# A change to a kernel

A Trainium2 kernel in raw Bass. Each change is traced through the code before it is run; then its result is given, and at the end why.

## The inputs

From the reference program:

~~~python
D_MODEL = 1024
BATCH = 1
SEQ = 512
DEPTH = 1
CHUNK = 64
EPS = 1e-6
POOL_WINDOWS = (2, 4, 8, 16)
POOL_WIDTH = D_MODEL
POOL_GROUP = POOL_WIDTH // len(POOL_WINDOWS)
LRU_WIDTH = D_MODEL
LRU_BLOCKS = 16
LRU_BLOCK = LRU_WIDTH // LRU_BLOCKS
CONV_WIDTH = 4
LRU_C = 8.0
SB_HEADS = 8
SB_HEAD_DIM = 128
SB_WIDTH = SB_HEADS * SB_HEAD_DIM
Q_BLOCK = 128
N_BRANCH = 3
IN_COLS = POOL_WIDTH + LRU_WIDTH + 3 * SB_WIDTH + N_BRANCH * D_MODEL
D_FF = ((8 * D_MODEL + 3 * 256 - 1) // (3 * 256)) * 256
DEPTH_2 = 2
HEAD_DIM = 64
MOBA_HEADS = 8
MOBA_BLOCK = 256
MOBA_TOPK = 3
MOBA_QCHUNK = 16
DIFF_HEADS = 4
DIFF_HEAD_DIM = 64
DIL_HEADS = 8
DIL_CONFIGS = ((128, 1), (512, 4), (2048, 16))
DIL_BLOCK = 128
MLA_HEADS = 4
MLA_Q_RANK = 256
MLA_KV_RANK = 128
MLA_NOPE_DIM = 128
MLA_ROPE_DIM = 64
MLA_V_DIM = 128
ROPE_THETA = 10000.0
REL_BUCKETS = 32
REL_MAX_DIST = 1024
N_BIAS_HEADS = MOBA_HEADS + DIFF_HEADS + DIL_HEADS
D_FF_2 = 2816
CONV_WIDTH_2 = 3
NEG = -1e30
def setup_inputs(seed=0):
    out = dict(first_inputs(seed))
    for name, value in second_inputs(seed + 1).items():
        if name != "x":
            out[name + "_2"] = value
    return out
def setup_inputs(seed=0):
    import zlib
    import numpy as np
    out = dict(_drawn_inputs(seed))
    spreads = {}
    factors = {'norm_mix': 3.035,
     'b_gate': 8.0,
     'b_rg': 8.0,
     'b_ig': 8.0,
     'q_norm': 8.0,
     'k_norm': 8.0,
     'norm_ffn': 3.776,
     'even_norm1_2': 4.173,
     'diff_subln_2': 5.131,
     'odd_norm1_2': 8.0,
     'mla_q_norm_2': 8.0,
     'mla_kv_norm_2': 8.0,
     'ffn_norm_2': 3.43,
     'ffn_conv_b_2': 4.972}
    for name, (base, spread) in spreads.items():
        noise = np.random.default_rng([zlib.crc32(name.encode()), seed]).standard_normal(out[name].shape)
        drawn = base * np.exp(spread * noise) if base else spread * noise
        out[name] = __import__('jax').numpy.asarray(drawn.astype(out[name].dtype))
    for name, factor in factors.items():
        out[name] = (out[name] * factor).astype(out[name].dtype)
    return out
~~~

## The kernel

This version passes the check below. Parts that the changes do not touch are left out, as marked.

~~~python
from contextlib import ExitStack
import math
import numpy as np
import concourse.bass as bass
from concourse import mybir
F32 = mybir.dt.float32
F32R = mybir.dt.float32r
ALU = mybir.AluOpType
ACT = mybir.ActivationFunctionType
AX = mybir.AxisListType
P = 128
S = 512
D = 1024
KT = D // P
NB = S // P
# ... lines 16 to 19 left out
CHUNK = KT * 2 * P
DOWN = HALF * P
NEG = -1e30
# ... lines 23 to 38 left out
STAGES = [("qk", 8, 0), ("v", 4, 0), ("mix", len(MIX), 0), ("out", 4, 0), ("ffn0", FT, 0), ("down0", 16, 1),
          ("eqk", 4, 0), ("ev", 4, 0), ("mq", 4, 0), ("eout", 4, 0), ("ffn1", FT, 0), ("down1", 16, 1),
          ("oqk", 6, 0), ("ov", 2, 0), ("mla", 2, 0), ("oout", 4, 0), ("ffn2", FT, 0), ("down2", 16, 1)]
BASE, WHERE, COUNT = {}, {}, {name: count for name, count, _ in STAGES}
_n, _in = 0, [0, 0]
for _name, _count, _kind in STAGES:
    BASE[_name], WHERE[_name] = _n, _in[_kind]
    _n, _in[_kind] = _n + _count, _in[_kind] + _count
CHUNKS = _n
MAIN, DOWNS = _in
UNITS = [(kind, n, u) for kind, pairs in (("diff", 4), ("moba", 4), ("dil", 4), ("mla", 2)) for n in range(pairs)
# ... lines 50 to 62 stand in the diff
                  ("b_ig", 8), ("lru_lambda", 8), ("qk_norm", 16), ("norm_ffn", 8), ("even_norm", 8),
                  ("odd_norm", 8), ("mla_q_norm", 2), ("mla_kv_norm", 1), ("ffn_norm", 16), ("final", 8),
                  ("ffn_b", 2 * FT), ("ffn_w", 6 * FT), ("subln", 8), ("one_scale", 16), ("even_scale", 16),
                  ("odd_scale", 12), ("subln_factor", 8), ("edge", 64), ("eps", 1)]:
# ... lines 67 to 69 left out
def program(nc, wmain, wdown, xin, cols_in, mats_in, rg_in, rope_in, onehot_in, add_in, rel_in, lam_in, out, table):
# ... lines 71 to 78 left out
    raw = place("raw", [P, 2, CHUNK])
    wh = place("w_high", [P, 2, CHUNK], F32R)
    wl = place("w_low", [P, 2, CHUNK], F32R)
    xT = place("x_residual", [P, KT, S])
    mla_qk_at = top[0]
    xh = place("x_high", [P, KT, S], F32R)
    xl = place("x_low", [P, KT, S], F32R)
    cols = place("columns", [P, NCOL])
    mats = place("matrices", [P, 8, P])
    ones, ident, negtri, negones, negmask, mask01, small_rot, pick = (mats[:, j, :] for j in range(8))
    rstd = place("rstd", [P, S])
    tmpa = place("temp_a", [P, 2, S])
    tmpb = place("temp_b", [P, 2, S])
    gs = place("gate_scaled", [P, 2, S])
# ... lines 93 to 99 left out
    qk = over("qk", [P, 16, S], 0)
# ... lines 101 to 126 left out
    yt = over("y_tokens", [P, NB, D], 24)
    tq = over("probs", [P, NB, S], 32)
    pts = over("probs_t", [P, 2, S], 36)
    qs = over("q_stage", [P, 2, S], 38)
    bt = over("bias", [P, 2, S], 40)
    rope = over("rope", [P, 2, S], 42)
    mla_qk = place("mla_qk", [P, KT, S], at=mla_qk_at)
# ... lines 134 to 152 left out
    dss = small[:, 24:40].rearrange("p (q h) -> p q h", q=NB)
# ... lines 154 to 162 left out
    with ExitStack() as ctx:
        names = {}
        def sem(name):
            if name not in names:
                names[name] = ctx.enter_context(nc.semaphore(name))
            return names[name]
        bank = [ctx.enter_context(nc.psum_tensor(f"bank{b}", [P, S], F32)) for b in range(8)]
        raw_landed = [sem("raw_landed_0"), sem("raw_landed_1")]
        high_ready, low_ready = sem("high_ready"), sem("low_ready")
# ... lines 172 to 176 left out
        class Steps:
            def __init__(self, eng, semaphore):
                self.eng, self.semaphore, self.n, self.here = eng, semaphore, 0, 0
            def __call__(self, instruction):
# ... lines 181 to 183 left out
                self.eng.wait_ge(self.semaphore, self.n)
        def repeat(eng, rounds, steps=None, per=0):
# ... lines 186 to 196 left out
        def col(name, k, n=1):
            if type(k) is int:
                return cols[:, COLS[name] + k:COLS[name] + k + n]
            return cols[:, bass.ds(k + COLS[name], n)]
        def tile(t, k, n=1):
# ... lines 202 to 207 stand in the diff
        @block.sync
        def _(sp_):
            def stream(name, count, down):
                source, width = (wdown, DOWN) if down else (wmain, CHUNK)
                n0, at = BASE[name], WHERE[name]
                def load(i, c):
# ... lines 214 to 216 left out
                    sp_.dma_start(raw[:, c, 0:width], src).then_inc(raw_landed[c], 16)
# ... lines 218 to 223 left out
            first, second = slice(0, CHUNK // 2), slice(CHUNK // 2, CHUNK)
            def load_x(n):
                sp_.dma_start(xT[:, 2 * n:2 * n + 2, :], xin[:, 2 * n:2 * n + 2, :]).then_inc(x_landed[n], 16)
            sp_.dma_start(raw[:, 0, first], wmain[0, :, first]).then_inc(begin_landed[0], 16)
# ... lines 228 to 230 left out
            sp_.dma_start(raw[:, 0, second], wmain[0, :, second]).then_inc(raw_landed[0], 16)
            load_x(2)
            load_x(3)
            sp_.dma_start(raw[:, 1, first], wmain[1, :, first]).then_inc(begin_landed[1], 16)
            sp_.dma_start(raw[:, 1, second], wmain[1, :, second]).then_inc(raw_landed[1], 16)
# ... lines 236 to 248 left out
        def _(pe):
            def products(target, stationary, moving, start=True, stop=True, arrive=None):
                n = len(stationary)
                for k, ((sh, sl), (mh, ml)) in enumerate(zip(stationary, moving)):
                    if arrive and k % arrive[2] == 0:
                        piece(arrive[0], arrive[1], k // arrive[2])
                    pe.matmul(target, sh, ml, start=start and k == 0, stop=False)
                    pe.matmul(target, sh, mh, start=False, stop=False)
                    last = pe.matmul(target, sl, mh, start=False, stop=stop and k == n - 1)
                return last
            def weights(c, j, kts=KT, width=2 * P, at=0):
                w = [slice(at + k * width + j * P, at + k * width + (j + 1) * P) for k in range(kts)]
                return [(wh[:, c, s], wl[:, c, s]) for s in w]
            def acts(h, l, first=0, kts=KT):
                return [(h[:, first + k, :], l[:, first + k, :]) for k in range(kts)]
# ... lines 264 to 278 left out
            def both_columns(c, x, read, target, ready, x_ready, at, n):
                for j in range(2):
                    pe.wait_ge(sem(read), at + j + 1)
                for k in range(KT):
# ... lines 283 to 285 left out
                    for j in range(2):
                        last = products(bank[target + j][:, :], weights(c, j)[k:k + 1], x[k:k + 1],
                                        start=k == 0, stop=k == KT - 1)
                        if k == KT - 1:
                            last.then_inc(sem(ready), 1)
            def feature_major(name, chunks, x, ready, read, free_after, x_ready, norm=None, first=0):
# ... lines 292 to 295 left out
                def tiles(i, n, c, j):
                    pe.wait_ge(sem(read), i * 4 + (2 * n + j + 1))
                    products(bank[first + 2 * c + j][:, :], weights(c, j), x,
                             arrive=None if j else (i * 2, n0 + n, 2)).then_inc(sem(ready), 1)
                both_columns(0, x, read, first, ready, x_ready, 0, n0)
                if norm:
                    norm_sum(norm)
                tiles(0, 1, 1, 0)
                tiles(0, 1, 1, 1)
                for i in repeat(pe, chunks // 2 - 1):
# ... lines 306 to 312 stand in the diff
                n0 = BASE[name]
                for i in repeat(pe, chunks // 2):
                    for c in range(2):
                        w = [(wh[:, c, k * S:(k + 1) * S], wl[:, c, k * S:(k + 1) * S]) for k in range(KT // 2)]
                        for b in range(NB):
                            if c == 0:
                                pe.wait_ge(sem(read), i * 4 + (b + 1))
                            tokens = slice(b * P, (b + 1) * P)
                            last = products(bank[b][:, :],
                                            [(h[:, tokens], l[:, tokens]) for h, l in x[4 * c:4 * c + 4]], w,
# ... lines 323 to 328 stand in the diff
                    pe.wait_ge(sem(s), v)
                if free:
                    pe.wait_ge(sem(free[0]), free[1])
                credit(read0, 2)
                credit(read1, 2)
                n0 = BASE[name]
                def part(i, n, c, x, read, x_ready=None):
                    if x_ready:
                        both_columns(c, x, read, 2 * c, ready, x_ready, at, n0 + 2 * n + c)
                        return
                    for j in range(2):
                        pe.wait_ge(sem(read), i * 2 + (at + 2 * n + j + 1))
                        products(bank[2 * c + j][:, :], weights(c, j), x,
                                 arrive=None if j else (i * 2, n0 + 2 * n + c, 2)).then_inc(sem(ready), 1)
                part(0, 0, 0, x0, read0, x0_ready)
                if norm:
                    norm_sum(norm)
                    pe.wait_ge(sem(free[0]), free[1] + 2)
# ... lines 347 to 350 left out
            def down(name, x, ready, read, free_after, x_ready, n):
# ... lines 352 to 355 left out
                def column(i, j):
                    pe.wait_ge(sem(read), i * 2 + (n * (KT + 2) + j + 1))
# ... lines 358 to 368 left out
            def last_column(chunk0, x, ready, read):
                def half(h, c, ks, **kw):
# ... lines 371 to 389 left out
                pe.wait_ge(sem(read), 2 * (KT + 2) + KT)
                half(0, 0, every, stop=False, arrive=(0, chunk0, 3))
                half(0, 1, every, start=False, arrive=(0, chunk0 + 1, 3)).then_inc(sem(ready), 1)
# ... lines 393 to 396 left out
                half(1, 1, slice(4, HALF), start=False).then_inc(sem(ready), 1)
                sums(1)
                spread(1)
            def scores(g, b):
                kind, m, u = UNITS[g]
                n = (b + 1) * P
                q = slice(b * P, n)
                if b == 0:
# ... lines 405 to 421 stand in the diff
                if 2 * g + b // 2:
                    pe.wait_ge(sem("pt_odd" if b % 2 else "pt_even"), 2 * g + b // 2)
                for k in range(b + 1):
                    last = pe.transpose(bank[4 + b % 2][:, k * P:(k + 1) * P], tq[:, b, k * P:(k + 1) * P], ident)
                last.then_inc(sem("t_ready"), 1)
            def values(g, b):
                kind, m, u = UNITS[g]
                pe.wait_ge(sem("pt_odd" if b % 2 else "pt_even"), 2 * g + b // 2 + 1)
                if b == 0 and g:
                    pe.wait_ge(sem("y_read"), g)
# ... lines 432 to 437 left out
            def attend(first, end):
# ... lines 439 to 441 left out
                for g in range(first, end):
                    for b in range(NB):
                        transposes(g, b)
                        if g + 1 < end:
                            scores(g + 1, b)
                        if (g, b) != (first, 0):
                            fill(g, b)
                        if b:
# ... lines 450 to 464 stand in the diff
                                stop=k == KT - 1)
                if k == KT - 1:
                    last.then_inc(sem("spare_ready"), 1)
            def out_product(name, half, t, k, target):
                n = 2 * half + t // 4
                if t % 4 == 0:
# ... lines 471 to 489 stand in the diff
            def mla_key(j):
                if j == 0:
                    chunk(0, BASE["mla"] + 1)
                products(spare(("uk", j)), weights(1, j, 1), [(ch[2], cl[2])]).then_inc(sem("spare_ready"), 1)
            def mla_value(b):
                tokens = slice(b * P, (b + 1) * P)
                products(spare(("uv", b)), [(ch[2][:, tokens], cl[2][:, tokens])],
                         [(wh[:, 1, 4 * P:8 * P], wl[:, 1, 4 * P:8 * P])]).then_inc(sem("spare_ready"), 1)
            def fill(g, b):
# ... lines 499 to 503 left out
                elif g == 9:
                    target = spare(("eturn", b))
                    pe.wait_ge(sem("y_token"), b + 1)
                    turn(target, 4 + b).then_inc(sem("spare_ready"), 1)
# ... lines 508 to 521 left out
                elif g == MLA:
                    target = spare(("oturn", b))
                    if b == 0:
                        pe.wait_ge(sem("y_read"), MLA)
                    turn(target, b).then_inc(sem("spare_ready"), 1)
                else:
                    t = 2 * (g - MLA - 1) + b // 2
                    first_half("oout", t, b % 2 * 2)
# ... lines 530 to 557 stand in the diff
                pe.wait_ge(sem("square_low"), t + 1)
                if t == 0:
                    pe.wait_ge(sem("exact_ready"), 2)
                for n, part in enumerate((sqh, sql)):
                    last = pe.matmul(bank[4][0:16, :], pick_r[:, 15 - t:31 - t], part[:, t % 4, :],
                                     start=t == 0 and n == 0, stop=t == 15 and n == 1)
                last.then_inc(sem("qk_sum"), 1)
            mixed = acts(xh, xl)
# ... lines 566 to 772 left out
            def ffn(n, v):
                paired(f"ffn{n}", FT, acts(xh, xl), acts(xh, xl), "f_ready", "f_scaled", "f_prod", [],
                       x0_ready=("xl_ready", KT * v), norm=v, at=n * (FT + 2),
                       free=(("out_read", "eo_read", "oo_read")[n], 10))
# ... lines 777 to 783 left out
            token_major("ev", 4, acts(xh, xl), "ev_ready", "ev_read", [("eqk_read", 12), ("token_copied", 2)])
            pe.wait_ge(sem("ev_read"), 12)
            attend(0, DIL)
            project_out("eout", "eo_ready", "eo_read", DIL, 0)
            ffn(1, 3)
            feature_major("oqk", 6, acts(xh, xl), "oqk_ready", "oqk_read", [], ("xl_ready", KT * 4), norm=4,
# ... lines 790 to 800 stand in the diff
            project_out("oout", "oo_ready", "oo_read", len(UNITS), 4)
            ffn(2, 5)
        @block.gpsimd
        def _(pool):
            def low(i, n, c, width=S):
                pool.wait_ge(high_ready, i + (n + 1))
                for p in range(PIECES):
                    part = slice(p * width, min((p + 1) * width, CHUNK if width == S else DOWN))
                    pool.tensor_tensor(wl[:, c, part], raw[:, c, part], wh[:, c, part].bitcast(F32),
                                       ALU.subtract).then_inc(low_ready, 1)
# ... lines 811 to 821 left out
                            low(i * 2, n0 + 2 * down + c, c)
            def query(g):
                kind, n, u = UNITS[g]
                half = slice(64 * u, 64 * u + 64)
# ... lines 826 to 834 stand in the diff
                    pool.wait_ge(sem("rope_staged"), 2 * n + u + 1)
                    pool.tensor_copy(qs[:, u, :], mla_qk[:, 2 * n + u, :]).then_inc(sem("q_staged"), 1)
                else:
                    first = {"moba": 0, "diff": 8, "dil": 0}[kind] + n
                    pool.tensor_copy(qs[half, u:u + 1, :], qk[half, first:first + 1, :]).then_inc(sem("q_staged"), 1)
                pool.wait_ge(sem("q_staged"), g + 1)
                if g >= 2:
                    pool.wait_ge(sem("s_read"), 4 * (g - 1))
                row = {"moba": 2 * n + u, "diff": 8 + n, "dil": 12 + 2 * n + u, "mla": MASK_ROW}[kind]
# ... lines 844 to 846 left out
                pool.dma_start(bt[:, u, :], src).then_inc(sem(f"bias_landed_{u}"), 16)
            def begin(g, lows, ready, ready_at, free, zeroed):
                pool.wait_ge(low_ready, PIECES * lows)
                pool.wait_ge(sem("d_read"), free)
                pool.wait_ge(sem(ready), ready_at)
                for u in range(2):
                    pool.memset(qs[64 - 64 * u:P - 64 * u, u, :], 0.0).then_inc(sem("qs_zero"), 1)
                    pool.wait_ge(sem("qs_zero"), zeroed + u + 1)
                if g == DIL:
                    for u in range(2):
                        pool.memset(gs[64 - 64 * u:P - 64 * u, u, :], 0.0).then_inc(sem("qs_zero"), 1)
# ... lines 858 to 860 left out
            for c in range(2):
                for p in range(PIECES):
                    part = slice(p * S, (p + 1) * S)
# ... lines 864 to 904 left out
        def _(act):
            step = Steps(act, sem("act_step"))
            def refill(c, n, i=0, width=CHUNK):
                if type(i) is not int:
                    act.wait_ge(raw_landed[c], i * 8 + 16 * (n // 2 + 1))
                else:
                    act.wait_ge(raw_landed[c], 16 * ((i + n) // 2 + 1))
                act.activation(wh[:, c, 0:width], raw[:, c, 0:width], ACT.Copy).then_inc(high_ready, 1)
# ... lines 913 to 944 left out
            def ffn(n, v, gain, g0):
# ... lines 946 to 948 left out
                for i in repeat(act, FT // 2):
# ... lines 950 to 964 left out
                    for j in range(2):
                        act.wait_ge(sem("f_prod"), i * 2 + (n * (FT + 2) + j + 3))
                        act.activation(tile(ah, i * 2 + j), tmpb[:, j, :], ACT.Copy).then_inc(sem("f_high"), 1)
# ... lines 968 to 974 left out
            def last_deviations():
                act.preload_act_table(ACT.Sqrt)
                act.wait_ge(sem("square_added"), KT * 6 - 2)
                for h, tokens in enumerate(token_halves):
# ... lines 979 to 982 left out
                    act.activation(last_std[:, 2 * h:2 * h + 2], bank[3][:, 2 * h:2 * h + 2], ACT.Sqrt,
                                   bias=col("eps", 0), scale=1.0 / D).then_inc(sem("std_ready"), 1)
            def exponent(g, b):
                u, n = UNITS[g][2], (b + 1) * P
                act.wait_ge(sem("s_read"), 4 * g + b + 1)
                act.activation(tq[:, b, 0:n], tq[:, b, 0:n], ACT.Exp, bias=nm[:, u, b:b + 1], scale=-1.0,
                               accum_out=rs[:, u, b:b + 1]).then_inc(sem("p_ready"), 1)
            def copy_even(g, b):
                act.wait_ge(sem("t_ready"), 4 * g + b + 1)
                if 4 * g + b >= 2:
# ... lines 993 to 1001 stand in the diff
                    exponent(first, b)
                for g in range(first, end):
                    for b in range(NB):
                        if b % 2 == 0:
# ... lines 1006 to 1043 stand in the diff
                        mla_copy(("uq", 3 + at // 2), qk[:, 11 + at // 2, :], scale=192 ** -0.5)
                    elif at in (8, 10, 12, 14):
                        mla_copy(("uq", at // 2 - 4), mla_qk[:, at // 2 - 4, :], scale=192 ** -0.5)
                    elif 15 <= at < 19:
                        mla_copy(("uk", at - 15), mla_qk[:, at - 11, :])
                    elif 19 <= at < 23:
                        mla_copy(("uv", at - 19), vt[:, at - 19, S:2 * S])
            def project_out(name, ready, read, v, gain, g0, turned):
# ... lines 1052 to 1060 stand in the diff
                act.wait_ge(sem(ready), KT)
                refill(1, BASE[name] + 5)
            def begin(c):
                act.wait_ge(begin_landed[c], 16)
                act.activation(wh[:, c, 0:CHUNK // 2], raw[:, c, 0:CHUNK // 2], ACT.Copy).then_inc(sem("begin_high"), 1)
            def finish(c):
                act.wait_ge(raw_landed[c], 16)
                act.activation(wh[:, c, CHUNK // 2:CHUNK], raw[:, c, CHUNK // 2:CHUNK], ACT.Copy)\
                    .then_inc(high_ready, 1)
# ... lines 1070 to 1074 left out
            def squares(*tiles):
                for t in tiles:
                    act.activation(qk[:, 8 + t, :], xT[:, t, :], ACT.Square).then_inc(sem("x_square"), 1)
# ... lines 1078 to 1121 left out
                    act.wait_ge(sem("token_copied"), 1)
# ... lines 1123 to 1256 left out
            act.wait_ge(sem("oqk_read"), 16)
            for t in range(3):
                if t == 2:
                    act.wait_ge(sem("c_sum"), 1)
                act.activation(tmpb[:, t % 2, :], qk[:, 8 + t, :], ACT.Square).then_inc(sem("c_square"), 1)
# ... lines 1262 to 1273 left out
        def _(dve):
            step = Steps(dve, sem("dve_step"))
# ... lines 1276 to 1318 left out
                dve.tensor_copy(token_rstd, bank[source][:, 0:NB]).then_inc(sem("token_copied"), 1)
                dve.wait_ge(sem("token_copied"), n)
# ... lines 1321 to 1358 left out
            def ffn(n, v, gain, g0):
                inverse(v)
                for i in repeat(dve, FT // 2, step, 2 if n else 0):
# ... lines 1362 to 1365 left out
                    if n:
                        for j in range(2):
# ... lines 1368 to 1373 left out
                            dve.scalar_tensor_tensor(a[:, 2:S], gs[:, j, 0:S - 2], col("ffn_w", i * 2 + (k + j)),
                                                     a[:, 2:S], ALU.mult, ALU.add).then_inc(sem("f_conv"), 1)
# ... lines 1376 to 1380 left out
                    for j in range(2):
                        dve.wait_ge(sem("f_high"), i * 2 + (n * FT + j + 1))
                        dve.tensor_tensor(tile(al, i * 2 + j), tmpb[:, j, :], tile(ah, i * 2 + j).bitcast(F32),
                                          ALU.subtract).then_inc(sem("f_low"), 1)
                    dve.wait_ge(sem("f_low"), i * 2 + (n * FT + 2))
                residual("d_ready", "d_read", v + 1, gain, g0, n)
            def shifted(g, b):
                u, n = UNITS[g][2], (b + 1) * P
                dve.wait_ge(sem(f"bias_landed_{u}"), 16 * (g // 2 + 1))
                dve.wait_ge(sem("s_ready"), 4 * g + b + 1)
# ... lines 1391 to 1397 stand in the diff
                dve.wait_ge(sem("t_ready"), 4 * g + b + 1)
                if 4 * g + b >= 2:
                    dve.wait_ge(sem("pv_done"), 4 * g + b - 1)
                dve.tensor_copy(pts[:, 1, 0:(b + 1) * P], bank[5][:, 0:(b + 1) * P]).then_inc(sem("pt_odd"), 1)
            def blocks(t, n=P):
                return t.rearrange("p (b n) -> p b n", b=NB)
            def normalised(g):
# ... lines 1405 to 1407 left out
                if kind != "diff":
                    dh, c = (P, (4 + 2 * n + u) * P) if kind == "mla" else (64, n * P + 64 * u)
                    dve.tensor_tensor(yt[:, :, c:c + dh], blocks(bank[6][:, 0:NB * dh]),
                                      rd[:, u, :].unsqueeze(2).to_broadcast([P, NB, dh]), ALU.mult)\
                       .then_inc(sem("y_read"), 1)
                    return
                if u:
                    step(dve.tensor_scalar(rd[:, 1, :], rd[:, 1, :], nlam, None, ALU.mult))
                dve.tensor_tensor(blocks((tmpa, tmpb)[u][:, 0, :]), blocks(bank[6][:, :]),
                                  rd[:, u, :].unsqueeze(2).to_broadcast([P, NB, P]), ALU.mult)\
                   .then_inc(sem("y_read"), 1)
                if u:
                    dve.wait_ge(sem("y_read"), g + 1)
                    y, w = yt[:, :, (4 + n) * P:(5 + n) * P], blocks(tmpa[:, 1, :])
# ... lines 1422 to 1434 stand in the diff
                for g in range(first, end):
                    for b in range(NB):
                        if b % 2:
# ... lines 1438 to 1474 stand in the diff
                elif g == 8:
# ... lines 1476 to 1482 stand in the diff
                elif DIL <= g < MLA:
                    at = 4 * (g - DIL) + b
# ... lines 1485 to 1500 stand in the diff
                dve.wait_ge(sem("xh_ready"), t + 1)
                dve.scalar_tensor_tensor(xl[:, t, :], xT[:, t, :], col("norm_mix", t), xh[:, t, :].bitcast(F32),
                                         ALU.mult, ALU.subtract).then_inc(sem("xl_ready"), 1)
            for t in range(1, KT):
                dve.wait_ge(sem("x_square"), t + 1)
                step(dve.tensor_tensor(tmpb[:, 0, :], tmpb[:, 0, :] if t > 1 else qk[:, 8, :], qk[:, 8 + t, :], ALU.add))
            dve.sem_inc(sem("squares_ready"), 1)
            inverse(0)
            def lambdas():
                dve.wait_ge(inputs_landed, 4 * 16)
                for k in range(2):
                    step(dve.tensor_tensor(tmpa[:, 0, 0:64], lamb[:, 2 * k, :], lamb[:, 2 * k + 1, :], ALU.mult))
                    dve.tensor_reduce(lam2[:, k:k + 1], tmpa[:, 0, 0:64], AX.X, ALU.add).then_inc(sem("lambda_sums"), 1)
# ... lines 1514 to 1720 left out
            dve.wait_ge(sem("c_sum"), 3)
# ... lines 1722 to 1764 left out
def _constants():
    p = np.arange(P)
    upper = (p[None, :] > p[:, None]).astype(np.float32)
    rot = np.zeros((P, P), np.float32)
# ... lines 1769 to 1772 left out
    mats = np.stack([np.ones((P, P)), np.eye(P), -(p[:, None] >= p[None, :]).astype(np.float32),
                     -np.ones((P, P)), np.where(upper > 0, 0.0, NEG), upper, rot, np.tile(p == 15, (P, 1))], axis=1).astype(np.float32)
    freq = (np.float32(10000.0) ** (-np.arange(32, dtype=np.float32) / np.float32(32))).astype(np.float32)
    angle = (np.arange(S, dtype=np.float32)[None, :] * freq[:, None]).astype(np.float32)
    rope = np.stack([np.tile(np.cos(angle), (4, 1)), np.tile(np.sin(angle), (4, 1))], axis=1).astype(np.float32)
# ... lines 1778 to 1782 left out
    add = np.stack([causal] * 12 + [dilated] * 8 + [causal]).astype(np.float32)
# ... lines 1784 to 1787 left out
def _layout(x, norm_mix, w_in, b_gate, w_pool, pool_scale, conv_w, conv_b, w_rg, b_rg, w_ig, b_ig, lru_lambda,
# ... lines 1789 to 1796 left out
    uq = mla_w_uq_2[0].reshape(2 * P, 4, 192)
    uq = np.concatenate([uq[:, :, :P].reshape(2 * P, -1), uq[:, :, P:].reshape(2 * P, -1)], axis=1)
# ... lines 1799 to 1816 left out
    mats, rope, onehot, add, edge = _constants()
# ... lines 1818 to 1854 left out
~~~

## The check

Each version is built for the chip and then run in the instruction-level simulator with its race detector on. The run must end, and the outputs must be finite and agree with the reference within bounds. A version can fail by a data race, a semaphore race, a deadlock, NaN or inf, wrong values, a read of memory that it has not written, or a refusal by the build. The simulator fills memory that was never written with NaN and refuses most reads of bytes that still belong to an earlier tile.

## Change 1, to the kernel above

~~~diff
--- before.py
+++ after.py
@@ -50,13 +50,15 @@
          for u in range(2)]
 MOBA, DIL, MLA = 8, 16, 24
 SPARE = {}
-for _use in ([("mq", t) for t in range(8)] + [("eturn", t) for t in range(4)] + [("eout", t) for t in range(8)]
+for _use in ([("mq", t) for t in range(8)] + [("eturn", t) for t in range(4)] + [("eout", t) for t in range(6)]
              + [("rot", 0), ("uq", 4), ("uq", 5), ("rot", 1), ("rot", 2)] + [("uq", j) for j in range(4)]
              + [("uk", j) for j in range(4)] + [("uv", b) for b in range(4)]
-             + [("oturn", t) for t in range(4)] + [("oout", t) for t in range(8)]):
+             + [("oturn", t) for t in range(4)] + [("oout", t) for t in range(6)]):
     SPARE[_use] = len(SPARE)
-TURN_BANK = (4, 5, 7, 6)
-OUT_BANK = (2, 3, 0, 1, 4, 5, 6, 7)
+SPARE_BANK = {use: (7, 2)[n % 2] for use, n in SPARE.items()}
+SCORES = ((0, 0), (1, 0), (0, P), (3, 0))
+TURN_BANK = (3, 0, 1, 6)
+OUT_BANK = (7, 2, 3, 0, 1, 6, 4, 5)
 COLS = {}
 _at = 0
 for _name, _k in [("norm_mix", 8), ("b_gate", 24), ("pool_scale", 8), ("conv_w", 32), ("conv_b", 8), ("b_rg", 8),
@@ -202,6 +204,13 @@
             if type(k) is int:
                 return t[:, k, :]
             return t[:, bass.ds(k, 1), :].rearrange("p a s -> p (a s)")
+        def spare_bank(use):
+            return bank[SPARE_BANK[use]][:, :]
+        def spare_read(use):
+            return sem(f"spare_read_{SPARE[use] % 2}")
+        def spare_free(eng, *uses):
+            for use in uses:
+                eng.wait_ge(spare_read(use), SPARE[use] // 2 + 1)
         def cut(k, n):
             return slice(k, k + n) if type(k) is int else bass.ds(k, n)
         block = ctx.enter_context(nc.Block())
@@ -306,7 +315,7 @@
                     for c in range(2):
                         for j in range(2):
                             tiles(i, 2 + c, c, j)
-            def token_major(name, chunks, x, ready, read, free_after):
+            def token_major(name, chunks, x, ready, read, free_after, behind_first=None):
                 for s, v in free_after:
                     pe.wait_ge(sem(s), v)
                 credit(read, 4)
@@ -323,6 +332,8 @@
                                             start=c == 0, stop=c == 1, arrive=None if b else (i * 2, n0 + c, 1))
                             if c == 1 or b == NB - 1:
                                 last.then_inc(sem(ready), 1)
+                            if behind_first and c == 0 and b == 0:
+                                behind_first()
             def paired(name, chunks, x0, x1, ready, read0, read1, free_after, x0_ready=None, x1_ready=None,
                        norm=None, at=0, free=None):
                 for s, v in free_after:
@@ -405,17 +416,19 @@
                     pe.wait_ge(sem("q_staged"), g + 1)
                     if kind == "mla":
                         pe.wait_ge(sem("rope_staged"), g - MLA + 1)
-                if g:
-                    pe.wait_ge(sem("s_read"), 4 * (g - 1) + b + 1)
+                read = (4 * g - 1, 4 * g - 2, 4 * g + 1, 4 * g)[b]
+                if read > 0:
+                    pe.wait_ge(sem("s_read"), read)
+                target = bank[SCORES[b][0]][:, SCORES[b][1]:SCORES[b][1] + n]
                 if kind == "mla":
                     if g == MLA and b == 0:
-                        pe.wait_ge(sem("spare_read"), SPARE["uv", 3] + 1)
+                        spare_free(pe, ("uv", 2), ("uv", 3))
                         pe.wait_ge(sem("roped"), 3)
-                    pe.matmul(bank[b][:, 0:n], qs[:, u, q], mla_qk[:, 4 + 2 * m + u, 0:n], start=True, stop=False)
-                    last = pe.matmul(bank[b][:, 0:n], gs[:, u, q], qk[:, 11, 0:n], start=False, stop=True)
+                    pe.matmul(target, qs[:, u, q], mla_qk[:, 4 + 2 * m + u, 0:n], start=True, stop=False)
+                    last = pe.matmul(target, gs[:, u, q], qk[:, 11, 0:n], start=False, stop=True)
                 else:
                     k = {"moba": 4, "diff": 12, "dil": 4}[kind] + m
-                    last = pe.matmul(bank[b][:, 0:n], qs[:, u, q], qk[:, k, 0:n], start=True, stop=True)
+                    last = pe.matmul(target, qs[:, u, q], qk[:, k, 0:n], start=True, stop=True)
                 last.then_inc(sem("s_ready"), 1)
             def transposes(g, b):
                 pe.wait_ge(sem("p_ready"), 4 * g + b + 1)
@@ -450,15 +463,15 @@
                             values(g, b - 1)
                     values(g, NB - 1)
             def spare(use):
-                if SPARE[use]:
-                    pe.wait_ge(sem("spare_read"), SPARE[use])
-                return bank[7][:, :]
+                if SPARE[use] > 1:
+                    pe.wait_ge(spare_read(use), SPARE[use] // 2)
+                return spare_bank(use)
             def turn(target, t):
                 for b in range(NB):
                     last = pe.transpose(target[:, b * P:(b + 1) * P], yt[:, b, t * P:(t + 1) * P], ident)
                 return last
             def moba_product(t, k):
-                target = spare(("mq", t)) if k == 0 else bank[7][:, :]
+                target = spare(("mq", t)) if k == 0 else spare_bank(("mq", t))
                 if t % 2 == 0 and k % 2 == 0:
                     piece(0, BASE["mq"] + t // 2, k // 2)
                 last = products(target, weights(t // 2 % 2, t % 2)[k:k + 1], acts(xh, xl)[k:k + 1], start=k == 0,
@@ -471,19 +484,25 @@
                     piece(0, BASE[name] + n, k)
                 w = slice(k * S + t % 4 * P, k * S + (t % 4 + 1) * P)
                 h, l = YS[name, half]
-                return products(target, [(wh[:, n % 2, w], wl[:, n % 2, w])], [(h[k], l[k])], start=k == 0, stop=k == 3)
+                whole = t >= 6
+                return products(target, [(wh[:, n % 2, w], wl[:, n % 2, w])], [(h[k], l[k])],
+                                start=k == 0 and not (whole and half), stop=k == 3 and not (whole and not half))
             def first_half(name, t, k):
-                last = out_product(name, 0, t, k, spare((name, t)) if k == 0 else bank[7][:, :])
+                if t == 0:
+                    spare_free(pe, (name[0] + "turn", k))
+                last = out_product(name, 0, t, k, spare((name, t)) if k == 0 else spare_bank((name, t)))
                 if k == 3:
                     last.then_inc(sem("spare_ready"), 1)
             def rotate(n):
+                if n:
+                    spare_free(pe, ("uq", 3 + n))
                 pe.matmul(spare(("rot", n)), small_rot, qk[:, 11 + n, :], start=True, stop=True)\
                   .then_inc(sem("spare_ready"), 1)
             def mla_query(j, k):
                 if j == 4 and k == 0:
                     pe.wait_ge(sem("cl_ready"), 3)
                     chunk(0, BASE["mla"])
-                last = products(spare(("uq", j)) if k == 0 else bank[7][:, :], weights(0, j, 2, 6 * P)[k:k + 1],
+                last = products(spare(("uq", j)) if k == 0 else spare_bank(("uq", j)), weights(0, j, 2, 6 * P)[k:k + 1],
                                 [(ch[k], cl[k])], start=k == 0, stop=k == 1)
                 if k:
                     last.then_inc(sem("spare_ready"), 1)
@@ -530,28 +549,21 @@
                     first_half("oout", t, b % 2 * 2 + 1)
             def project_out(name, ready, read, units, turned):
                 first, heads = YT[name, 1], 2 if name == "eout" else 1
-                free = (("pt_even", 2 * units), ("pt_odd", 2 * units), ("spare_read", SPARE[name, 5] + 1), ("y_read", units))
+                pe.wait_ge(sem("s_read"), 4 * units)
                 for h in range(4):
                     if h == 3:
                         for t in (6, 7):
-                            pe.wait_ge(sem("s_read"), 4 * units)
+                            pe.wait_ge(sem("pt_odd" if t % 2 else "pt_even"), 2 * units)
                             for k in range(4):
-                                last = out_product(name, 0, t, k, bank[t - 6][:, :])
-                            last.then_inc(sem("spare_ready"), 1)
+                                out_product(name, 0, t, k, bank[OUT_BANK[t]][:, :])
                     pe.wait_ge(sem("y_read"), units - heads * (3 - h))
-                    pe.wait_ge(sem(free[h][0]), free[h][1])
                     turn(bank[TURN_BANK[h]], first + h).then_inc(sem("turned"), 1)
                 credit(read, 4)
-                for k in range(4):
-                    pe.wait_ge(sem("turn_read"), turned + k + 1)
-                    for t in range(4):
-                        if k == 0 and t >= 2:
-                            pe.wait_ge(sem("spare_read"), SPARE[name, 4 + t] + 1)
-                        last = out_product(name, 1, t, k, bank[OUT_BANK[t]][:, :])
-                        if k == 3:
-                            last.then_inc(sem(ready), 1)
-                for t in range(4, KT):
+                spare_free(pe, (name, 4), (name, 5))
+                for t in range(KT):
                     for k in range(4):
+                        if t == 0:
+                            pe.wait_ge(sem("turn_read"), turned + k + 1)
                         last = out_product(name, 1, t, k, bank[OUT_BANK[t]][:, :])
                     last.then_inc(sem(ready), 1)
             def qk_sum(t):
@@ -790,11 +802,13 @@
                           first=2)
             pe.wait_ge(sem("d_read"), 20)
             token_scales(4)
-            for t in range(3):
-                pe.wait_ge(sem("c_square"), t + 1)
-                pe.matmul(bank[6 + t // 2][:, :], ones, tile(tmpb, t % 2), start=t != 1,
-                          stop=t != 0).then_inc(sem("c_sum"), 1)
-            token_major("ov", 2, acts(xh, xl), "ov_ready", "ov_read", [("oqk_read", 16), ("token_copied", 3)])
+            def compressed_sums():
+                for t in range(3):
+                    pe.wait_ge(sem("c_square"), t + 1)
+                    pe.matmul(bank[6 + t // 2][:, :], ones, tmpb[:, t % 2, :], start=t != 1,
+                              stop=t != 0).then_inc(sem("c_sum"), 1)
+            token_major("ov", 2, acts(xh, xl), "ov_ready", "ov_read", [("oqk_read", 16), ("token_copied", 3)],
+                        compressed_sums)
             pe.wait_ge(sem("ov_read"), 8)
             pe.wait_ge(sem("c_var"), 2)
             attend(DIL, len(UNITS))
@@ -826,9 +840,9 @@
                 if g >= 2:
                     pool.wait_ge(sem("s_ready"), 4 * (g - 1))
                 if g == MOBA or kind == "moba" and u == 0:
-                    pool.wait_ge(sem("spare_read"), SPARE["mq", 2 * n] + 1)
+                    spare_free(pool, ("mq", 2 * n))
                 if g == MLA:
-                    pool.wait_ge(sem("spare_read"), SPARE["uq", 3] + 1)
+                    spare_free(pool, ("uq", 2), ("uq", 3))
                     pool.wait_ge(sem("roped"), 3)
                 if kind == "mla":
                     pool.tensor_copy(gs[half, u, :], qk[half, n + 12, :]).then_inc(sem("rope_staged"), 1)
@@ -993,9 +1007,14 @@
                     act.wait_ge(sem("pv_done"), 4 * g + b - 1)
                 act.activation(pts[:, 0, 0:(b + 1) * P], bank[4][:, 0:(b + 1) * P], ACT.Copy)\
                    .then_inc(sem("pt_even"), 1)
-            def spare_refill(use, c, n):
-                act.wait_ge(sem("spare_ready"), SPARE[use] + 1)
-                refill(c, n)
+            def spare_refill(use, c, n, second):
+                part = slice(CHUNK // 2, CHUNK) if second else slice(0, CHUNK // 2)
+                if not second:
+                    act.wait_ge(sem("spare_ready"), SPARE[use] + 1)
+                    act.wait_ge(raw_landed[c], 16 * (n // 2 + 1))
+                half = act.activation(wh[:, c, part], raw[:, c, part], ACT.Copy)
+                if second:
+                    half.then_inc(high_ready, 1)
             def attend(first, end):
                 act.preload_act_table(ACT.Exp)
                 for b in range(NB):
@@ -1006,38 +1025,38 @@
                             copy_even(g, b)
                         if g + 1 < end:
                             exponent(g + 1, b)
-                        spare_read(g, b)
-                        if b == 1:
-                            refilled(g)
+                        spare_out(g, b)
+                        if b % 2:
+                            refilled(g, b == 3)
                     if g == MOBA - 1:
                         act.wait_ge(sem("diff_var"), 1)
                         act.activation(dss, dss, ACT.Sqrt).then_inc(sem("diff_std"), 1)
                         act.preload_act_table(ACT.Exp)
-            def refilled(g):
+            def refilled(g, second):
                 if g in (2, 4, 6):
-                    spare_refill(("mq", g - 1), g // 2 % 2 ^ 1, BASE["mq"] + 1 + g // 2)
+                    spare_refill(("mq", g - 1), g // 2 % 2 ^ 1, BASE["mq"] + 1 + g // 2, second)
                 elif g == 9:
-                    spare_refill(("mq", 7), 1, BASE["mq"] + 5)
+                    spare_refill(("mq", 7), 1, BASE["mq"] + 5, second)
                 elif g == 14:
-                    spare_refill(("eout", 3), 0, BASE["eout"] + 2)
+                    spare_refill(("eout", 3), 0, BASE["eout"] + 2, second)
                 elif g == 20:
-                    spare_refill(("uq", 3), 0, BASE["mla"] + 2)
+                    spare_refill(("uq", 3), 0, BASE["mla"] + 2, second)
                 elif g == 22:
-                    spare_refill(("uv", 3), 1, BASE["mla"] + 3)
+                    spare_refill(("uv", 3), 1, BASE["mla"] + 3, second)
                 elif g == 27:
-                    spare_refill(("oout", 3), 0, BASE["oout"] + 2)
+                    spare_refill(("oout", 3), 0, BASE["oout"] + 2, second)
             def turn_high(name, half, t, source):
                 act.activation(YS[name, half][0][t], source, ACT.Copy,
                                scale=col("subln" if name == "eout" else "one_scale", YT[name, half] + t))\
                    .then_inc(sem("turn_high"), 1)
             def mla_copy(use, target, **kw):
                 act.wait_ge(sem("spare_ready"), SPARE[use] + 1)
-                act.activation(target, bank[7][:, :], ACT.Copy, **kw).then_inc(sem("spare_read"), 1)
-            def spare_read(g, b):
+                act.activation(target, spare_bank(use), ACT.Copy, **kw).then_inc(spare_read(use), 1)
+            def spare_out(g, b):
                 if g in (9, MLA):
                     name, use = ("eout", "eturn") if g == 9 else ("oout", "oturn")
                     act.wait_ge(sem("spare_ready"), SPARE[use, b] + 1)
-                    turn_high(name, 0, b, bank[7][:, :])
+                    turn_high(name, 0, b, spare_bank((use, b)))
                 elif DIL <= g < MLA:
                     at = 4 * (g - DIL) + b
                     if at in (2, 4):
@@ -1052,9 +1071,9 @@
                 for h in range(4):
                     act.wait_ge(sem("turned"), turned + h + 1)
                     turn_high(name, 1, h, bank[TURN_BANK[h]][:, :])
-                spare_refill((name, 7), 1, BASE[name] + 3)
+                refill(1, BASE[name] + 3)
                 for t in range(KT):
-                    if t == 4:
+                    if t == 3:
                         act.wait_ge(sem(ready), 4)
                         refill(0, BASE[name] + 4)
                     split_x(v, t, gain, g0, (read, 4))
@@ -1391,7 +1410,8 @@
                 if g:
                     dve.wait_ge(sem("t_ready"), 4 * (g - 1) + b + 1)
                 dve.sem_inc(sem("shift_begun"), 1)
-                dve.tensor_tensor_reduce(tq[:, b, 0:n], bank[b][:, 0:n], bt[:, u, 0:n][:, ::-1], -1.0,
+                scores = bank[SCORES[b][0]][:, SCORES[b][1]:SCORES[b][1] + n]
+                dve.tensor_tensor_reduce(tq[:, b, 0:n], scores, bt[:, u, 0:n][:, ::-1], -1.0,
                                          3.0e38, ALU.add, ALU.min, nm[:, u, b:b + 1])\
                    .then_inc(sem("s_read"), 1)
             def copy_odd(g, b):
@@ -1422,13 +1442,13 @@
                     step(dve.tensor_tensor(y, blocks(tmpa[:, 0, :]), blocks(tmpb[:, 0, :]), ALU.add))
                     step(dve.tensor_tensor(w, y, y, ALU.mult))
                     step(dve.tensor_reduce(dss[:, :, n:n + 1], w, AX.X, ALU.add))
-            def diff_normed():
-                dve.wait_ge(sem("diff_std"), 1)
-                step(dve.reciprocal(dss, dss))
-                for h in range(4):
-                    y = yt[:, :, (4 + h) * P:(5 + h) * P]
-                    dve.tensor_tensor(y, y, dss[:, :, h:h + 1].to_broadcast([P, NB, P]), ALU.mult)\
-                       .then_inc(sem("y_token"), 1)
+            def diff_normed(h):
+                if h == 0:
+                    dve.wait_ge(sem("diff_std"), 1)
+                    step(dve.reciprocal(dss, dss))
+                y = yt[:, :, (4 + h) * P:(5 + h) * P]
+                dve.tensor_tensor(y, y, dss[:, :, h:h + 1].to_broadcast([P, NB, P]), ALU.mult)\
+                   .then_inc(sem("y_token"), 1)
             def attend(first, end):
                 for b in range(NB):
                     shifted(first, b)
@@ -1438,37 +1458,38 @@
                             copy_odd(g, b)
                         if g + 1 < end:
                             shifted(g + 1, b)
-                        if g == MOBA and b == 3:
-                            diff_normed()
-                        spare_read(g, b)
+                        if MOBA + 1 <= 4 * (g - MOBA) + b + MOBA <= MOBA + 4:
+                            diff_normed(4 * (g - MOBA) + b - 1)
+                        spare_out(g, b)
                     normalised(g)
                     if g == MOBA - 1:
                         dve.tensor_scalar(dss, dss, 1.0 / P, EPS, ALU.mult, ALU.add).then_inc(sem("diff_var"), 1)
             def moba_copy(t):
                 target = t // 2 + 4 * (t % 2)
                 dve.wait_ge(sem("spare_ready"), SPARE["mq", t] + 1)
-                dve.scalar_tensor_tensor(qk[:, target, :], bank[7][:, :], col("even_scale", target), rstd[:, :],
-                                         ALU.mult, ALU.mult).then_inc(sem("spare_read"), 1)
+                dve.scalar_tensor_tensor(qk[:, target, :], spare_bank(("mq", t)), col("even_scale", target), rstd[:, :],
+                                         ALU.mult, ALU.mult).then_inc(spare_read(("mq", t)), 1)
             def turn_low(name, half, t, source, high, read):
                 dve.wait_ge(sem("turn_high"), high)
                 h, l = YS[name, half]
                 dve.scalar_tensor_tensor(l[t], source, col("subln" if name == "eout" else "one_scale", YT[name, half] + t),
-                                         h[t].bitcast(F32), ALU.mult, ALU.subtract).then_inc(sem(read), 1)
+                                         h[t].bitcast(F32), ALU.mult, ALU.subtract).then_inc(read, 1)
             def half_added(name, t):
                 dve.wait_ge(sem("spare_ready"), SPARE[name, t] + 1)
-                dve.tensor_tensor(xT[:, t, :], xT[:, t, :], bank[7 if t < 6 else t - 6][:, :], ALU.add)\
-                   .then_inc(sem("spare_read"), 1)
+                dve.tensor_tensor(xT[:, t, :], xT[:, t, :], spare_bank((name, t)), ALU.add)\
+                   .then_inc(spare_read((name, t)), 1)
             def rotated(n):
                 x, use = qk[:, 11 + n, :], SPARE["rot", n]
                 if n == 0:
                     dve.wait_ge(sem("rope_landed"), 16)
                 dve.wait_ge(sem("spare_ready"), use + 1)
-                dve.tensor_tensor(tmpb[:, 0, :], bank[7][:, :], rope[:, 1, :], ALU.mult).then_inc(sem("spare_read"), 1)
-                dve.wait_ge(sem("spare_read"), use + 1)
+                dve.tensor_tensor(tmpb[:, 0, :], spare_bank(("rot", n)), rope[:, 1, :], ALU.mult)\
+                   .then_inc(spare_read(("rot", n)), 1)
+                spare_free(dve, ("rot", n))
                 step(dve.tensor_tensor(x, x, rope[:, 0, :], ALU.mult))
                 dve.tensor_tensor(x, x, tmpb[:, 0, :], ALU.add).then_inc(sem("roped"), 1)
                 dve.wait_ge(sem("roped"), n + 1)
-            def spare_read(g, b):
+            def spare_out(g, b):
                 if g < 7:
                     if b == 3:
                         moba_copy(g)
@@ -1476,7 +1497,7 @@
                     if b == 3:
                         moba_copy(7)
                 elif g == 9:
-                    turn_low("eout", 0, b, bank[7][:, :], b + 1, "spare_read")
+                    turn_low("eout", 0, b, spare_bank(("eturn", b)), b + 1, spare_read(("eturn", b)))
                 elif 10 <= g < DIL:
                     if b == 3:
                         half_added("eout", g - 10)
@@ -1485,16 +1506,13 @@
                     if at in (0, 5, 6):
                         rotated((0, 5, 6).index(at))
                 elif g == MLA:
-                    turn_low("oout", 0, b, bank[7][:, :], 8 + b + 1, "spare_read")
+                    turn_low("oout", 0, b, spare_bank(("oturn", b)), 8 + b + 1, spare_read(("oturn", b)))
                 elif g > MLA and b % 2:
                     half_added("oout", 2 * (g - MLA - 1) + b // 2)
             def project_out(name, ready, read, v, gain, g0, high):
                 for h in range(4):
-                    if h == 3:
-                        half_added(name, 6)
-                        half_added(name, 7)
-                    turn_low(name, 1, h, bank[TURN_BANK[h]][:, :], high + h + 1, "turn_read")
-                dve.wait_ge(sem("spare_read"), SPARE[name, 7] + 1)
+                    turn_low(name, 1, h, bank[TURN_BANK[h]][:, :], high + h + 1, sem("turn_read"))
+                spare_free(dve, (name, 4), (name, 5))
                 residual(ready, read, v, gain, g0, banks=OUT_BANK)
             dve.wait_ge(cols_landed, 16)
             for t in range(KT):
~~~

### Trace

1. The diff in order, facts only.
- SPARE loses eout/oout 6 and 7, and its uses alternate between banks 7 and 2. SCORES puts b=0 and b=2 in bank 0, b=1 in bank 1, b=3 in bank 3. TURN_BANK and OUT_BANK are new.
- Helpers `spare_bank`, `spare_read`, `spare_free`; semaphores `spare_read_0/1`.
- `token_major` gains `behind_first`.
- `scores`: new `s_read` thresholds and targets.
- `spare`, `moba_product`, `out_product` (start/stop for t>=6), `first_half`, `rotate`, `mla_query`.
- PE `project_out` is rewritten; the c_sum matmuls move into `token_major("ov")`.
- Pool waits use `spare_free`.
- ACT: refills are split over b=1 and b=3; `spare_out`; `project_out` refill waits.
- DVE: `shifted` source, `diff_normed(h)` spread out, parity increments, `half_added` 6 and 7 gone.

2. Numbers of SPARE: mq 0-7, eturn 8-11, eout 12-17, rot0 18, uq4 19, uq5 20, rot1 21, rot2 22, uq0-3 23-26, uk 27-30, uv 31-34, oturn 35-38, oout 39-44. For number n, earlier uses of its parity number n//2. `spare` waits for n//2: n=1 none, n=22 eleven (0..20), n=44 twenty-two. `spare_free` waits n//2+1. All counts match.

3. Can a parity semaphore's wait be met by another increment? ACT (`mla_copy`) and DVE (`rotated`, `turn_low`, `half_added`, `moba_copy`) both increment. A read of n waits `spare_ready` n+1, and PE makes n only after the read of n-2. Increments on one parity are therefore serial. With a single semaphore they would not have been; the split closes it.

4. Does `spare_ready` still match? Before rot0: 8+4+6 = 18 products, and rot0 is 18. The removed t=6,7 increments leave together with their SPARE entries.

5. Scores in bank 0. After (g,b) is read, `s_read` is 4g+b+1. b=0 waits 4g-1, the read of (g-1,2), last user of bank 0. b=1 waits 4g-2, the read of (g-1,1). b=2 waits 4g+1, the read of (g,0). b=3 waits 4g. For g=0 the values are -1, -2, 1, 0, so only b=2 waits. Columns of b=2 are 128..511, exactly to the bank end. In the MLA pair, start on b=2 clears the bits of b=0's columns, but b=0 was complete and read. Sound.

6. Can the b=2 wait hang? PE `scores(g+1,2)` needs DVE `shifted(g+1,0)`, which needs `scores(g+1,0)` and `t_ready` 4g+1, both from earlier PE work, and the bias, which Pool's DMA loads. DVE runs `shifted(g+1,0)` before `copy_odd(g,1)`, after `normalised(g-1)`, whose values precede. No cycle.

7. Bank 2's earlier owner: ev (PE waits `ev_read` 12) and ov (`ov_read` 8). Bank 7 in the second attend: read for c_var, and PE waits `c_var` 2. Bank 3 comes under the same ov wait.

8. Operands once covered by the total count. Moba query n reads qk[n], from mq 2n: `spare_free(pool, ("mq", 2 * n))`. Does the key qk[4+n], from mq 2n+1, still have a waiter? PE passes `spare(("mq", 3))` waiting for mq1's read before scores(8); mq5 waits mq3 and mq7 waits mq5. eturn1 (9) waits four odd reads, mq7 included, before scores(14). Ordered.

9. `rotate(1)` reads qk[12] from uq4 and `rotate(2)` qk[13] from uq5: `spare_free(pe, ("uq", 3 + n))` names both. Pool at MLA waits uq2 and uq3, which cover both parities. Scores at MLA waits uv2 (17 odd) and uv3 (18 even), all reads so far.

10. `first_half` t=0 needs YS[name,0][k]. It waits for (name[0]+"turn", k), incremented by `turn_low`, itself after `turn_high`. k=0..3 give 8..11, and all are passed before t=1.

11. `diff_normed`: 4(g-8)+b in 1..4 gives (8,1),(8,2),(8,3),(9,0) with h=0..3. fill(9,b) waits `y_token` b+1; the last comes at DVE (9,0), after `shifted(10,0)`, whose scores PE issued before. `diff_std` comes from ACT at the end of g=7. No cycle.

12. Split refill. At b=1 ACT waits `spare_ready` and `raw_landed` 16*(n//2+1), equal to the old wait; only the b=3 half increments `high_ready`. Does that cover the first half? The Trainium skill's PSUM page describes ScalarE's queue as strict FIFO, and here both halves are on that engine with other activations between, so the later completion follows the first. Users come later: mq+2 refilled at g=2 is needed at mq4; oout1 refilled at g=22 at g=27. The exact fill lines are left out.

13. PE `project_out`. `s_read` 4*units frees banks 0, 1, 3 for turns 0-2. Turn 3 uses bank 6 after `y_read` units. t=6 goes to bank 4 after `pt_even` 2*units, t=7 to bank 5 after `pt_odd`. Half 0 has start at k=0 and no stop; half 1 has no start and stops at k=3. Nothing else writes banks 4/5 between, so bits stay set and both halves add. The residual then takes the whole sum, so dropping `half_added` 6,7 loses nothing.

14. Half 1 banks: t=0 bank 7 and t=1 bank 2 after `spare_free` 4 and 5; t=2..5 use 3,0,1,6, the turn banks, after all four `turn_read`. Slot 1 refill: ACT passed `turned`+4, whose transposes follow t=6,7; the Trainium skill's TensorE page says matmuls complete in program order. Slot 0 refill waits `ready` 4, and t=0..3 are its only readers.

15. ffn after it: `free` 10 (credit 4 plus six reads) frees t=0..5, banks 7,2,3,0,1,6; the first part writes 0 and 1. Could `norm_sum` touch 4 or 5 before 12? Its bank is left out, but `both_columns` takes x_ready across all KT tiles first; tile 7's xl follows its residual read. Its exact wait line is unprinted.

16. c_sum move. Before PE reaches it, it now needs oqk_read 16, token_copied 3 and ov chunk 0. ACT waits `c_sum` 1 before its third square, so chunk 0's refill must precede that on ACT; those lines are left out, and no printed line contradicts it. ov_ready first increments after the sums; banks 6/7 differ from 0-3. `tmpb[:, t % 2, :]` is the same view.

17. DVE `spare_free(4),(5)` covers `half_added` 0..5 before residual. Names: local `spare_read` functions became `spare_out`, so the outer helper is visible.

18. No printed line yields a fault. The riskiest access is bank 0 shared by b=0 and b=2, closed by `4 * g + 1`; next is the half refill signalled once, closed by queue order. Left-out ACT order around ov is the remaining risk. The forecast is a pass.

Verdict before the run: it passes the check (chance of passing: 82 in 100).

### Result

The version passed the check. It also gave the right result on a Trainium2 chip.

## Why change 1 passed

A near version failed with a semaphore race:

~~~text
SemaphoreRace: DVE (I-12817) increments semaphore 179:spare_read from 21 to 22 and is not ordered after PE (I-6708)'s wait for it >= 21, which can be met by Activation (I-10314) (incremented it to 21) and also by this update: on hardware the wait may pass after either.
~~~

From that version to this one (the hunks that bear on the fault; 8 others are left out):

~~~diff
--- before.py
+++ after.py
@@ -207,4 +207,9 @@
         def spare_bank(use):
             return bank[SPARE_BANK[use]][:, :]
+        def spare_read(use):
+            return sem(f"spare_read_{SPARE[use] % 2}")
+        def spare_free(eng, *uses):
+            for use in uses:
+                eng.wait_ge(spare_read(use), SPARE[use] // 2 + 1)
         def cut(k, n):
             return slice(k, k + n) if type(k) is int else bass.ds(k, n)
@@ -460,5 +465,5 @@
             def spare(use):
                 if SPARE[use] > 1:
-                    pe.wait_ge(sem("spare_read"), SPARE[use] - 1)
+                    pe.wait_ge(spare_read(use), SPARE[use] // 2)
                 return spare_bank(use)
             def turn(target, t):
@@ -484,8 +489,12 @@
                                 start=k == 0 and not (whole and half), stop=k == 3 and not (whole and not half))
             def first_half(name, t, k):
+                if t == 0:
+                    spare_free(pe, (name[0] + "turn", k))
                 last = out_product(name, 0, t, k, spare((name, t)) if k == 0 else spare_bank((name, t)))
                 if k == 3:
                     last.then_inc(sem("spare_ready"), 1)
             def rotate(n):
+                if n:
+                    spare_free(pe, ("uq", 3 + n))
                 pe.matmul(spare(("rot", n)), small_rot, qk[:, 11 + n, :], start=True, stop=True)\
                   .then_inc(sem("spare_ready"), 1)
@@ -1043,6 +1052,6 @@
             def mla_copy(use, target, **kw):
                 act.wait_ge(sem("spare_ready"), SPARE[use] + 1)
-                act.activation(target, spare_bank(use), ACT.Copy, **kw).then_inc(sem("spare_read"), 1)
-            def spare_read(g, b):
+                act.activation(target, spare_bank(use), ACT.Copy, **kw).then_inc(spare_read(use), 1)
+            def spare_out(g, b):
                 if g in (9, MLA):
                     name, use = ("eout", "eturn") if g == 9 else ("oout", "oturn")
@@ -1476,10 +1485,10 @@
                 dve.wait_ge(sem("spare_ready"), use + 1)
                 dve.tensor_tensor(tmpb[:, 0, :], spare_bank(("rot", n)), rope[:, 1, :], ALU.mult)\
-                   .then_inc(sem("spare_read"), 1)
-                dve.wait_ge(sem("spare_read"), use + 1)
+                   .then_inc(spare_read(("rot", n)), 1)
+                spare_free(dve, ("rot", n))
                 step(dve.tensor_tensor(x, x, rope[:, 0, :], ALU.mult))
                 dve.tensor_tensor(x, x, tmpb[:, 0, :], ALU.add).then_inc(sem("roped"), 1)
                 dve.wait_ge(sem("roped"), n + 1)
-            def spare_read(g, b):
+            def spare_out(g, b):
                 if g < 7:
                     if b == 3:
~~~

The easiest place to break is the counting of reads of the two alternating spare banks, because both ACT (`mla_copy`) and DVE (`rotated`, `half_added`, `turn_low`, `moba_copy`) do the reading.

In the near version all reads incremented one `spare_read`, and PE waited for `SPARE[use] - 1`. Use 22 is `("rot", 2)`, so that wait is for 21, matching the message. The Activation increment to 21 is the read of `("uq", 5)`, number 20: ACT's only earlier increment of `spare_read` is the read of `("uq", 4)`, and its next, `("uq", 0)`, number 23, needs 22 reads first. The DVE increment from 21 to 22 is the read of `("rot", 1)`, number 21. Product 21 had waited only for 20 reads, so nothing ordered its DVE read after ACT's. The count could reach 21 with bank 7 still being read by ACT, and with `qk[:, 13, :]`, which `rotate(2)` reads, unwritten.

The passing version counts each bank separately with `sem(f"spare_read_{SPARE[use] % 2}")`, and PE waits for `SPARE[use] // 2`. Use 22 waits for 11 reads, those of uses 0, 2, ... 20. A product of one parity is issued only after the previous read of that parity, so its increments form one chain across both engines. `spare_free(pe, ("uq", 3 + n))` names the operand's own read.

The deciding rule comes from the message: an increment that a wait did not count, and by which the wait can also be met in place of one that it counted, must be ordered after that wait or after the increments that it counted.

The trace in hindsight. The forecast was right. Step 3 decided it: PE "makes n only after the read of n-2", and "With a single semaphore they would not have been" is what the near run shows. Step 9 closed the operand reads. The final step ranked bank 0, shared by two score blocks, as the riskiest access; the near version's fault was in the read counter instead. Steps 12, 15 and 16 rested partly on left-out lines: the fill lines, the `norm_sum` wait and ACT's order around `ov`. Step 12 also took completion order from a FIFO queue. The pass settles these for the simulator. The separate chip run gave the right result, but does not prove that every ordering there is guaranteed.

To carry over. When a scratch bank becomes two and different engines read them, check for every wait on the read counter that each increment it does not count is ordered after the wait or after the increments that it counts; one chain of ordered increments is enough. A single running count that was serial with one bank need not stay serial with two.
